# A change to a kernel

A Trainium2 kernel in raw Bass. Each change is traced through the code before it is run; then its result is given, and at the end why.

## The inputs

From the reference program:

~~~python
D_MODEL = 1024
BATCH = 1
SEQ = 256
DEPTH = 1
HEAD_DIM = 64
Q_BLOCK = 128
EPS = 1e-6
NEG = -1e30
FORCE_SCORE = 1e4
SB_HEADS = 8
SB_W = SB_HEADS * HEAD_DIM
NSA_HEADS = 8
NSA_GROUPS = 2
NSA_HPG = NSA_HEADS // NSA_GROUPS
NSA_W = NSA_HEADS * HEAD_DIM
NSA_KV_W = NSA_GROUPS * HEAD_DIM
CMP_LEN = 32
CMP_STRIDE = 16
SEL_BLOCK = 64
SEL_TOPN = 4
WINDOW = 256
HGRN_HEADS = 4
HGRN_DK = 128
HGRN_DV = 128
HGRN_K_W = HGRN_HEADS * HGRN_DK
HGRN_V_W = HGRN_HEADS * HGRN_DV
HGRN_CHUNK = 64
N_BRANCH = 3
IN_SPLITS = (SB_W, SB_W, SB_W, NSA_W, 6 * NSA_KV_W, 3 * NSA_HEADS, HGRN_K_W, HGRN_K_W, HGRN_V_W, HGRN_V_W, N_BRANCH * D_MODEL)
IN_WIDTH = sum(IN_SPLITS)
PEER_HEADS = 8
PEER_NKEYS = 128
PEER_EXPERTS = PEER_NKEYS * PEER_NKEYS
PEER_TOPK = 16
PEER_QDIM = 128
PEER_TOK_CHUNK = 128
DEPTH_2 = 2
N_A_LAYERS = DEPTH_2 // 2
N_B_LAYERS = DEPTH_2 - N_A_LAYERS
D_FF = 256 * ((8 * D_MODEL // 3 + 255) // 256)
CONV_WIDTH = 3
N_HEADS = D_MODEL // (2 * HEAD_DIM)
def setup_inputs(seed=0):
    out = dict(first_inputs(seed))
    for name, value in second_inputs(seed + 1).items():
        if name != "x":
            out[name + "_2"] = value
    return out
def setup_inputs(seed=0):
    import zlib
    import numpy as np
    out = dict(_drawn_inputs(seed))
    spreads = {}
    factors = {'norm_mix': 3.025,
     'norm_ffn': 15.169,
     'hgrn_norm': 6.316,
     'g_kv_2': 3.285,
     'g_subln_2': 50.901,
     'nsa_cmp_pe': 5.588}
    for name, (base, spread) in spreads.items():
        noise = np.random.default_rng([zlib.crc32(name.encode()), seed]).standard_normal(out[name].shape)
        drawn = base * np.exp(spread * noise) if base else spread * noise
        out[name] = jnp.asarray(drawn.astype(out[name].dtype))
    for name, factor in factors.items():
        out[name] = (out[name] * factor).astype(out[name].dtype)
    return out
~~~

## The kernel

This version passes the check below. Parts that the changes do not touch are left out, as marked.

~~~python
from contextlib import ExitStack
import concourse.bass as bass
import concourse.mybir as mybir
import numpy as np
F32, F32R = mybir.dt.float32, mybir.dt.float32r
U32 = mybir.dt.uint32
ALU = mybir.AluOpType
ACT = mybir.ActivationFunctionType
AX = mybir.AxisListType
P = 128
T, D = 256, 1024
TT = T // P
KD = D // P
# ... lines 14 to 21 left out
KEYS = (slice(0, P), slice(P, BW))
# ... lines 23 to 27 left out
F_FF = 2816
FF_STEPS = F_FF // 256
# ... lines 30 to 36 left out
ROW = 2 * D
# ... lines 38 to 43 left out
def plan_panels():
    plan = []
    def add(name, count, pieces=1, words=PANEL, banks=(0, 1), spare=0):
        for j in range(count):
            b = banks[j % len(banks)] if banks else None
            plan.append((name, pieces, words, b, (b is not None) + spare))
    add("sb", 6)
    add("nsa_q", 2, pieces=4)
    add("nsa_kv", 3)
    add("nsa_gate", 1, words=KD * N_GATES, banks=(1,))
    add("hg", 8, banks=(1,))
    for _ in range(3):
        add("merge", 4, banks=(1, 0))
        add("branch", 2, pieces=2, banks=())
    add("w_out", 4, banks=())
# ... lines 59 to 65 stand in the diff
        add(name, 1, banks=())
    ffn("ffn0")
    add("conv_in", 1, spare=1)
    add("conv_in", 1, banks=(2,))
    add("conv_in", 9, banks=(0, 1, 2))
    add("conv_out", 4, banks=())
    ffn("ffn1")
    add("kv", 1, spare=1)
    add("kv", 4)
    ffn("ffn2")
    add("q", 1, spare=1)
# ... lines 77 to 80 left out
PLAN = plan_panels()
NP = len(PLAN)
# ... lines 83 to 85 left out
BANK = [e[3] for e in PLAN]
WORDS = [e[2] for e in PLAN]
LANDED = [16 * sum(PLAN[q][1] for q in range(p % SLOTS, p + 1, SLOTS)) for p in range(NP)]
EVAC = [sum(e[4] for e in PLAN[:p]) for p in range(NP + 1)]
SPARE = {n: k for k, n in enumerate(["ffn0", "conv_in", "ffn1", "kv", "ffn2", "q", "ffn3"])}
XPOSE = [("mix", 4), ("hg", 2), ("diff", 4)]
XBASE = {n: sum(b for _, b in XPOSE[:k]) for k, (n, _) in enumerate(XPOSE)}
# ... lines 93 to 98 left out
TILE_AT = {n: KD * k for k, n in enumerate(["f0", "conv", "f1", "kv", "f2", "attn", "f3"])}
GAIN = {n: KD * j for n, j in (("f0", 0), ("conv", 2), ("f1", 4), ("f2", 6), ("attn", 8), ("f3", 10))}
CMP_AT = KD * 12
GAIN.update(mix=P, peer=P + KD, kv=P + 2 * KD)
TAPS = P + 3 * KD
GAIN["diff"] = TAPS + CONV_W * KD
KEYS_AT = GAIN["diff"] + 1
assert CMP_AT + CMP_LEN == P
NORMS = [("mix", 2, 1 / D, 1.0), ("hg", 8, 1 / 128, 1.0), ("peer", 2, 1 / D, 1.0), ("final", 2, 1 / D, 1.0),
# ... lines 108 to 111 left out
NIDX = {n: k for k, (n, *_) in enumerate(NORMS)}
HEAD_NORMS = ("hg", "diff")
POSTS = [("p0", "conv"), ("pc", "f1"), ("p1", "kv"), ("p2", "attn"), ("pa", "f3"), ("p3", None)]
POST_AT = {n: k for k, (n, _) in enumerate(POSTS)}
HALF_AT = {after: k for k, (_, after) in enumerate(POSTS) if after}
HALVES = 2
HALVED = ["peer"] + [n for pair in POSTS for n in pair if n]
SUMS = {n: sum(0 if m in HEAD_NORMS else HALVES if m in HALVED else 1 for m, *_ in NORMS[:k + 1]) for k, (n, *_) in enumerate(NORMS)}
SCALE = {n: scale / factor ** 2 for n, _, scale, factor in NORMS}
BIAS = {n: EPS / factor ** 2 for n, _, _, factor in NORMS}
# ... lines 122 to 124 left out
SUM_STEPS = [1 if n in ("pc", "pa") else 3 for n, _ in POSTS]
# ... lines 126 to 131 left out
def build(nc, io):
    ctx = ExitStack()
    with ctx:
        place = {}
        def sb(name, shape, dt=F32):
            place[name] = -(-nc.sbuf_base // 32) * 32
            return ctx.enter_context(nc.sbuf_tensor(name, shape, dt))
        def over(name, shape, at, skip=0, dt=F32):
            return nc.alloc_sbuf_tensor_at(name, shape, dt, offset=place[at] + skip)
        def sem(name):
            return ctx.enter_context(nc.semaphore(name))
        raw = [sb(f"raw{s}", [P, PANEL]) for s in range(SLOTS)]
        hi = [sb(f"hi{s}", [P, PANEL], F32R) for s in range(SLOTS)]
# ... lines 145 to 152 stand in the diff
        al = sb("al", [P, 2, T], F32R)
        ident = sb("ident", [P, P])
        cols = sb("cols", [P, KEYS_AT + PE_KEYS])
        rowbuf = sb("rowbuf", [P, 3, P])
        gb = sb("gb", [P, D])
        minus_half = sb("minus_half", [P, 16])
        slopes = sb("slopes", [P, 8])
        ss = sb("ss", [P, len(NORMS), 16])
        rstd = sb("rstd", [P, len(NORMS), 16])
        iota16 = sb("iota16", [P, PE_K])
        ARENA = 16968
        arena = sb("arena", [P, ARENA])
        top = [0]
        def carve(*shape, at=None, dt=None):
            n = int(np.prod(shape))
            a = top[0] if at is None else at
            top[0] = a + n
            assert top[0] <= ARENA, (top[0], ARENA)
            v = arena[:, a:a + n]
            if dt is not None:
                v = v.bitcast(dt)
            if len(shape) == 2:
                v = v.rearrange("p (a b) -> p a b", a=shape[0])
            if len(shape) == 3:
                v = v.rearrange("p (a b c) -> p a b c", a=shape[0], b=shape[1])
            return v
# ... lines 179 to 187 left out
        sb_u = [carve(BW) for _ in range(2)]
        sb_p = [carve(BW) for _ in range(2)]
        sb_e = [[carve(P + 1), carve(T + 1)] for _ in range(2)]
        sb_a = [carve(BW) for _ in range(2)]
        sb_pt = [carve(3, P) for _ in range(2)]
# ... lines 193 to 196 left out
        cmp_blk = [carve(2, CMP_LEN // 2, N_CMP) for _ in range(2)]
# ... lines 198 to 207 left out
        n_sc = [carve(BW) for _ in range(4)]
        n_pt = [carve(3, P) for _ in range(4)]
# ... lines 210 to 220 left out
        m_t = carve(KD, T, at=mixer_base - CMP_LEN * HD)
        m_tmp = [carve(4, T, at=nsa_base + 4 * T * half) for half in range(2)]
        top[0] = 0
        late = [(FIRST["ffn0"] + j) % SLOTS for j in (1, 2)]
        home = [carve(ROW) for _ in range(6)]
# ... lines 226 to 232 stand in the diff
        q_last = home[4]
        xt = home[5].rearrange("p (k t) -> p k t", k=KD)
        assert len(rows) == PE_K and place["ol"] == place["oh"] + 4 * 3 * PAIRS * T and place["al"] == place["ah"] + 4 * 2 * T
        diag = over("diag", [P, DIAGS, P], "ah")[:, :, :]
        pe_sc = carve(2, PE_HEADS, PE_KEYS)
# ... lines 238 to 250 left out
        idx_now = sb("idx_now", [P, PE_K], U32)
        top[0] = 0
        spare_raw = carve(PANEL)
        spare_hi, spare_lo = (over(f"spare_{w}", [P, PANEL], "arena", 4 * top[0] + 4 * PANEL * j, F32R)[:, :] for j, w in enumerate(("hi", "lo")))
# ... lines 255 to 260 stand in the diff
        lam_in, lam_dot, lam_exp, lam = carve(4, HD), carve(2), carve(2), carve(1)
        stage_base = top[0] = -(-top[0] // 8) * 8
        cv_b, cv_c, cv_z = carve(2, T), carve(2, T), carve(2, T)
        cv_u = carve(2, T + CONV_W - 1)
        cv_tok = [carve(TT, PC) for _ in range(2)]
        top[0] = stage_base
        kvh, kvl = (over(f"kv{w}", [P, KD, T], "arena", 4 * top[0] + 4 * KD * T * j, F32R)[:, :, :] for j, w in enumerate("hl"))
# ... lines 268 to 270 left out
        df_sc = [carve(BW) for _ in range(4)]
        df_pt = [carve(3, P) for _ in range(2)]
        df_k = over("df_k", [P, DIFF_HEADS, T], "oh", 4 * D)[:, :, :]
        df_v = over("df_v", [P, TT, D], "ol", 4 * D)[:, :, :]
        df_o = xn[:, :, :]
        fh, fl = oh[:, 0, 0:2, :], ol[:, 0, 0:2, :]
        yh = oh[:, :, :, :].rearrange("p b k t -> p (b k) t")[:, 0:KD, :]
        yl = ol[:, :, :, :].rearrange("p b k t -> p (b k) t")[:, 0:KD, :]
        PS = ctx.enter_context(nc.psum_tensor("ps", [P, 4, 512], F32))
        ACC = ctx.enter_context(nc.psum_tensor("acc", [P, 4, 512], F32))
        def bank(b):
            return PS[:, b, :] if b < 4 else ACC[:, b - 4, :]
# ... lines 283 to 294 left out
        panel_used = sem("panel_used")
        evacuated = sem("evacuated")
# ... lines 297 to 331 left out
        out_summed, x_added = sem("out_summed"), sem("x_added")
        q_rows, q_turned, xt_ready = sem("q_rows"), sem("q_turned"), sem("xt_ready")
        q_last_ready, q_done, q_copied = sem("q_last_ready"), sem("q_done"), sem("q_copied")
        pe_chain, idx_ready, idx_copied = sem("pe_chain"), sem("idx_ready"), sem("idx_copied")
        row_landed = [sem(f"row_landed{k}") for k in range(PE_K)]
# ... lines 337 to 342 stand in the diff
        df_exp, df_mixed, df_turned, df_pt_ready = sem("df_exp"), sem("df_mixed"), sem("df_turned"), sem("df_pt_ready")
        df_out, df_o_ready = sem("df_out"), sem("df_o_ready")
        def wait(eng, s, value):
            if not isinstance(value, int) or value > 0:
                eng.wait_ge(s, value)
        def along(table, p, m=0, i=0):
            return table[p] + i * (table[p + m] - table[p]) if m else table[p]
# ... lines 350 to 364 left out
        def _(sp):
# ... lines 366 to 376 left out
            for j in range(2):
                wait(sp, lo_done, p - (SLOTS - 1))
                dst = raw[p % SLOTS][:, :].rearrange("p (k q d) -> p k q d", k=KD, q=4)
# ... lines 380 to 412 left out
            sp.dma_start(q_last.rearrange("p (k n) -> p k n", k=KD), rows_1024(io["peer_w_q"][0], 3 * PC)).then_inc(q_last_ready, 16)
            def load_spare(s, src):
# ... lines 415 to 418 left out
                sp.dma_start(spare_raw.rearrange("p (k n) -> p k n", k=KD), src).then_inc(spare_ready, 16)
            def load_ffn(f, s, following):
                l, k = f // 2, f % 2
                gate, up, down = (io[f"w_ffn_{n}_2"][l, k] for n in ("gate", "up", "down"))
# ... lines 423 to 427 left out
                if f == 0:
                    sp.wait_ge(panel_used, p0 - (SLOTS - 1))
                load(p0, column(gate, 0))
                if f == 0:
                    load_spare(s, column(up, 0))
                with sp.Fori(1, FF_STEPS) as i:
                    load(p0 + 1, column(gate, i), 3, i - 1)
                    load(p0 + 2, column(up, i), 3, i - 1)
# ... lines 436 to 438 left out
                load(p0 + 3 * FF_STEPS - 2, down_rows(FF_STEPS - 1))
# ... lines 440 to 472 left out
        def _(pool):
# ... lines 474 to 486 left out
            def norm_tile(name, t):
                k = NIDX[name]
                _, w, scale, factor = NORMS[k]
                c = slice(t * w // TT, (t + 1) * w // TT)
# ... lines 491 to 554 left out
            def gather(n):
                pool.wait_ge(idx_ready, n + 1)
                for r in range(GROUPS):
                    if isinstance(n, int) and r == 0:
                        pool.wait_ge(panel_used, FIRST["peer_q"])
                    if isinstance(n, int) and r == 1:
                        norm_tile("peer", 1)
                    if isinstance(n, int) and r == EARLY:
                        pool.wait_ge(panel_used, FIRST["ffn0"])
# ... lines 564 to 595 left out
            pool.wait_ge(evacuated, EVAC[FIRST["o"]])
# ... lines 597 to 609 left out
        def _(act):
            def split(p, m=0, i=0):
                s = p % SLOTS
                act.wait_ge(raw_ready[s], along(LANDED, p, m, i))
                wait(act, panel_used, p + m * i - (SLOTS - 1))
                nc.scalar.activation(hi[s][:, 0:WORDS[p]], raw[s][:, 0:WORDS[p]], ACT.Copy).then_inc(hi_done, 1)
            def evac(p, out, func=ACT.Copy, scale=1.0, in_=None, m=0, i=0):
                act.wait_ge(panel_used, p + m * i + 1)
                nc.scalar.activation(out, bank(BANK[p]) if in_ is None else in_, func, scale=scale).then_inc(evacuated, 1)
# ... lines 619 to 670 left out
            def step_nsa(p):
# ... lines 672 to 676 left out
                else:
                    k_, v_ = ((n_ksel, n_vsel), (n_kwin, n_vwin))[p - c0 - 1]
                    act.wait_ge(panel_used, p + 1)
                    b = bank(BANK[p])
                    nc.scalar.activation(k_, b[:, 0:T], ACT.Copy)
                    nc.scalar.activation(v_, b[:, T:2 * T].rearrange("p (t n) -> p t n", t=TT), ACT.Copy).then_inc(evacuated, 1)
# ... lines 683 to 704 left out
            evac(g0, gate_rows[0:N_GATES], func=ACT.Sigmoid, in_=bank(BANK[g0])[0:N_GATES, 0:T])
            act.wait_ge(gate_turned, 1)
            nc.scalar.activation(n_gate, bank(BANK[g0])[:, T:T + TT * N_GATES].rearrange("p (t n) -> p t n", t=TT), ACT.Copy).then_inc(gate_ready, 1)
# ... lines 708 to 800 left out
            for p in range(m0 + 4, FIRST["w_out"]):
                split(p + 2)
                if BANK[p] is not None:
# ... lines 804 to 806 left out
            for n, f in enumerate((slice(0, 4), slice(4, 6), slice(6, 8))):
                act.wait_ge(m_added, 3 + n)
                nc.scalar.activation(xh[:, f, :], m_t[:, f, :], ACT.Copy).then_inc(m_hi, 1)
# ... lines 810 to 812 left out
            act.wait_ge(panel_used, FIRST["w_out"])
            nc.scalar.activation(wo_hi, raw[p % SLOTS][:, :], ACT.Copy).then_inc(hi_done, 1 + 4)
            def square_rows(t):
                k = NIDX["peer"]
                for b in range(HALVES):
                    act.wait_ge(x_added, HALVES * t + b + 1)
                    half = slice(b * 512, (b + 1) * 512)
# ... lines 820 to 855 left out
            def weights(n):
                for r in range(GROUPS):
                    own = slice(r * GROUP, (r + 1) * GROUP)
# ... lines 859 to 871 left out
            def turn_tile(name, t, out=xh):
                for g, ks in enumerate(TILE_KS):
                    if name in TURN_AT:
                        act.wait_ge(tile_turned[t], TURN_AT[name] + g + 1)
                    else:
                        act.wait_ge(tile_lo[t], TILE_AT[name] - KD + ks[-1] + 1)
                    for k in ks:
                        c = GAIN[name] + k
                        nc.scalar.activation(out[:, k, t * P:(t + 1) * P], turned_tile(t, k), ACT.Copy, scale=cols[:, c:c + 1]).then_inc(tile_hi[t], 1)
            def split_spare(s):
                act.wait_ge(spare_ready, 16 * (s + 1))
                wait(act, spare_used, s)
                nc.scalar.activation(spare_hi, spare_raw, ACT.Copy).then_inc(spare_hi_done, 1)
# ... lines 885 to 916 stand in the diff
                k, after = NIDX[name], dict(POSTS)[name]
                n = X_AT[name]
                half = [slice(b * 512, (b + 1) * 512) for b in range(HALVES)]
                def square(t, b):
                    act.wait_ge(*sums[t][b])
# ... lines 922 to 952 left out
            def down_sums(name, f):
                return [[(sum_ready, SUM_AT[name] + 1), (sum_ready, SUM_AT[name] + 2)],
                        [(sum_ready, SUM_AT[name] + 3), (panel_used, FIRST[f"ffn{f}"] + 3 * FF_STEPS - 1)]]
            def project_sums(name, stage):
                p = FIRST[stage]
                return [[(panel_used, p + 2), (sum_ready, SUM_AT[name] + 1)], [(panel_used, p + 2), (panel_used, p + 4)]]
# ... lines 959 to 966 left out
            act.wait_ge(panel_used, p0 + 1)
# ... lines 968 to 972 left out
            for w, out in enumerate((cv_b, cv_c)):
                act.wait_ge(tok_turned, w + 1)
                nc.scalar.activation(out.rearrange("p f t -> p (f t)"), bank(w), ACT.Copy).then_inc(evacuated, 1)
# ... lines 976 to 995 left out
            def evac_v(j, b):
                nc.scalar.activation(df_v[:, :, j * PC:(j + 1) * PC], bank(b).rearrange("p (t n) -> p t n", t=TT), ACT.Copy).then_inc(evacuated, 1)
# ... lines 998 to 1000 left out
            act.wait_ge(panel_used, p0 + 1)
# ... lines 1002 to 1007 left out
            act.wait_ge(panel_used, p0 + 2)
# ... lines 1009 to 1011 left out
            act.wait_ge(panel_used, p0 + 3)
# ... lines 1013 to 1023 left out
            nc.scalar.activation(flat_k(1), bank(1), ACT.Copy).then_inc(evacuated, 1)
# ... lines 1025 to 1062 left out
            turn("diff", xh, "diff")
# ... lines 1064 to 1070 left out
        def _(dve):
# ... lines 1072 to 1081 left out
            def square(rows, dump, out):
                return v.scalar_tensor_tensor(out=dump, in0=rows, scalar=1.0, in1=rows, op0=ALU.mult, op1=ALU.mult, accum_out=out)
# ... lines 1084 to 1089 left out
            def turn(name, out_hi, out_lo, gain):
                for b in range((SEND[name] - SBASE[name]) // 2):
                    dve.wait_ge(turned_hi, SBASE[name] + 2 * b + 2)
                    src = (PS if name == "diff" else ACC)[:, b, :].rearrange("p (k t) -> p k t", k=2)
# ... lines 1094 to 1106 left out
            turn("mix", xh, xl, "mix")
# ... lines 1108 to 1110 left out
            def compressed():
                dve.wait_ge(evacuated, EVAC[FIRST["nsa_kv"] + 1])
                half = CMP_STRIDE // 2
                for g in range(2):
                    own = slice(g * HD, (g + 1) * HD)
# ... lines 1116 to 1286 left out
            def merged_low(f, n):
                dve.wait_ge(m_hi, n)
                v.tensor_tensor(xl[:, f, :], m_t[:, f, :], xh[:, f, :].bitcast(F32), ALU.subtract).then_inc(m_lo, 1)
            def merged(u):
                b, half = divmod(u, 2)
                dve.wait_ge(panel_used, m0 + MERGE_STEP * b + 4 + half + 1)
# ... lines 1293 to 1314 left out
            for p in range(m0 + 4, FIRST["w_out"]):
# ... lines 1316 to 1320 left out
                if p == m0 + 2 * MERGE_STEP + 4:
                    merged_low(slice(0, 4), 1)
# ... lines 1323 to 1328 left out
            def add_output(t):
                for b in range(HALVES):
                    if t:
                        dve.wait_ge(panel_used, FIRST["w_out"] + 2 * (b + 1))
# ... lines 1333 to 1336 left out
            def scale_rows(t):
                dve.wait_ge(x_added, HALVES * (t + 1))
                dve.wait_ge(rstd_ready[t], NIDX["peer"] + 1)
                for b in range(HALVES):
                    half = slice(b * 512, (b + 1) * 512)
# ... lines 1342 to 1373 left out
            def best_keys(n, t, h):
                then, sync, done = best_links(n, 0)
                scores = PS[:, :, :].rearrange("p (a g) (h k) -> p a (g h) k", a=2, h=PE_HEADS // 2) if t else pe_sc
                own = scores[:, :, bass.ds(h, 1), :].rearrange("p a h k -> p a (h k)")
                if isinstance(n, int) and n == 0:
                    own = PS[:, 0:2, 0:PE_KEYS]
# ... lines 1380 to 1422 left out
            def dots(n, t, r):
                for k in range(r * GROUP, (r + 1) * GROUP):
                    dve.wait_ge(row_landed[k], 16 * (n + 1))
                    v.scalar_tensor_tensor(out=rows[k][:, 0:D], in0=rows[k][:, 0:D], scalar=1.0, in1=xn[:, t, :], op0=ALU.mult, op1=ALU.mult,
                                           accum_out=pe_h[:, k:k + 1]).then_inc(u_used, 1)
            def weigh(n, r):
                own = slice(r * GROUP, (r + 1) * GROUP)
# ... lines 1430 to 1465 left out
            dve.wait_ge(panel_used, FIRST["ffn0"])
# ... lines 1467 to 1472 left out
            def turn_tile(name, t, out_hi=xh, out_lo=xl, groups=range(len(TILE_KS))):
                own = slice(t * P, (t + 1) * P)
# ... lines 1475 to 1501 left out
                dve.wait_ge(rstd_ready[t], k + 1)
                v.tensor_scalar(xn[:, t, :], x[:, t, :], rstd[:, k, t:t + 1], None, ALU.mult).then_inc(rows_ready[t], 1)
            turn_tile("f0", 0, groups=(2,))
            turn_tile("f0", 1)
            split_spare(SPARE["ffn0"])
# ... lines 1507 to 1536 stand in the diff
                product(p0 + 2, i, 3, i - 1)
                rest(i, fh, fl)
                if last + 1 < NP:
                    split(last + 1)
            def post(name, between=None, out_hi=xh, out_lo=xl):
                k, after = NIDX[name], dict(POSTS)[name]
                u, n = GAINS_AT[name], X_AT[name]
                half = [slice(b * 512, (b + 1) * 512) for b in range(HALVES)]
# ... lines 1545 to 1586 left out
            def conv(j):
# ... lines 1588 to 1595 left out
                dve.wait_ge(evacuated, along(EVAC, p0 + 1, 3, j))
                dve.wait_ge(panel_used, p0 + 3 * j + 2)
                v.tensor_tensor(cv_u[:, :, CONV_W - 1:], cv_c, bank(2).rearrange("p (f t) -> p f t", f=2), ALU.mult).then_inc(evacuated, 1)
                dve.wait_ge(evacuated, along(EVAC, p0 + 2, 3, j))
                wait(dve, cv_lo, j)
                tap = lambda w, f: cols[:, bass.ds(2 * j + (TAPS + w * KD + f), 1)]
# ... lines 1602 to 1686 left out
            for t in range(TT):
                own = slice(t * DIFF_HEADS, (t + 1) * DIFF_HEADS)
# ... lines 1689 to 1691 left out
            turn("diff", xh, xl, "diff")
# ... lines 1693 to 1698 left out
        def _(pe):
            def mm(out, l, r, first, last):
                return nc.tensor.matmul(out, l, r, start=first, stop=last)
            def begin(p, m=0, i=0):
                pe.wait_ge(lo_done, p + m * i + 1)
                if BANK[p] is not None:
                    wait(pe, evacuated, along(EVAC, p, m, i) - 1)
            def exact3(out, lh, ll, rh, rl, first, last):
                mm(out, lh, rh, first, False)
                mm(out, lh, rl, False, False)
                return mm(out, ll, rh, False, last)
            def views(p, kt):
                if p is None:
                    return [w.rearrange("p (k n) -> p k n", k=kt) for w in (spare_hi, spare_lo)]
                if p == FIRST["w_out"] + 3:
                    return [w.rearrange("p (k n) -> p k n", k=kt) for w in (wo_hi, wo_lo)]
                s = p % SLOTS
                return [w[s][:, :WORDS[p]].rearrange("p (k n) -> p k n", k=kt) for w in (hi, lo)]
            def feature_tile(p, f, out, kt=KD, rh=xh, rl=xl, stream=None):
                wh, wl = views(p, kt)
                c = slice(f * P, (f + 1) * P)
                for k in range(kt):
# ... lines 1721 to 1725 left out
                    last = exact3(out, wh[:, k, c], wl[:, k, c], rh[:, k, :], rl[:, k, :], k == 0, k == kt - 1)
                return last
            def token_tile(p, t, out, c=slice(0, PC), lh=xh, ll=xl, ks=range(KD), stream=None):
                wh, wl = views(p, KD)
                r = slice(t * P, (t + 1) * P)
# ... lines 1731 to 1737 left out
            def panel_a(p, m=0, i=0, stream=None, rh=xh, rl=xl):
                begin(p, m, i)
                for f in range(2):
                    last = feature_tile(p, f, bank(BANK[p])[:, f * T:(f + 1) * T], rh=rh, rl=rl, stream=None if f else stream)
                last.then_inc(panel_used, 1)
            def panel_b(p, m=0, i=0, n=PC, lh=xh, ll=xl):
# ... lines 1744 to 1746 left out
                last.then_inc(panel_used, 1)
# ... lines 1748 to 1767 left out
            def fill(p, parts=(0, 1)):
                if 0 in parts:
                    pe.wait_ge(lo_done, p + 1)
                    wait(pe, evacuated, EVAC[p] - (0 if h0 <= p <= m0 else 1))
# ... lines 1772 to 1781 left out
                if 1 in parts:
                    last.then_inc(panel_used, 1)
# ... lines 1784 to 1787 left out
            def sb_pair(i):
                j = 3 * (i // 2)
                pe.wait_ge(evacuated, EVAC[j + 1] + 1)
# ... lines 1791 to 1807 left out
                pe.wait_ge(evacuated, EVAC[j + 2] + 1)
                wait(pe, o_lo, i)
                for a in range(2):
# ... lines 1811 to 1815 left out
                    mm(bank(3)[r, P:T], sb_v[:, 1, val], sb_pt[a][:, 2, :], False, True).then_inc(sb_out, 1)
# ... lines 1817 to 1820 left out
            wh, wl = views(g0, KD)
            for k in range(KD):
                last = exact3(bank(BANK[g0])[0:N_GATES, 0:T], wh[:, k, :], wl[:, k, :], xh[:, k, :], xl[:, k, :], k == 0, k == KD - 1)
            last.then_inc(panel_used, 1)
# ... lines 1825 to 1838 left out
            pe.wait_ge(evacuated, EVAC[g0])
# ... lines 1840 to 1844 left out
            for g in range(2):
                if g:
                    pe.wait_ge(evacuated, EVAC[h0])
# ... lines 1848 to 1875 left out
            def nsa_sum(h, i, a):
                pe.wait_ge(n_pt_ready, 8 * i + 8)
                r = slice(a * HD, (a + 1) * HD)
                for t in range(TT):
                    out = bank(2)[r, t * P:(t + 1) * P]
                    mm(out, vc[0:CPAD, a, :], n_ptc[0:CPAD, a, t, :], True, False)
                    for br, val in enumerate((n_vsel, n_vwin)):
                        pt = n_pt[2 * br + a]
                        for s in range(t + 1):
                            last = mm(out, val[:, s, r], pt[:, t + s, :], False, br == 1 and s == t)
# ... lines 1886 to 1900 left out
            def hg_head(i):
                if i == 0:
                    pe.wait_ge(o_lo, 2 * PAIRS)
                for l in range(LEVELS):
                    pe.wait_ge(h_lev, 18 * i + 2 * l + 2)
                    for t in range(TT):
                        c = slice(t * P, (t + 1) * P)
                        mm(ACC[:, 2 * t + l // 4, (l % 4) * P:(l % 4 + 1) * P], k_lev[:, l, c], q_lev[:, l, c], True, True)
                pe.wait_ge(h_lev, 18 * i + 18)
                wait(pe, h_cross, i)
                mm(bank(3)[:, 0:P], k_x, q_x, True, True).then_inc(h_scored, 1)
                fill(m0 + 2 + i // 2, (i % 2,))
                wait(pe, h_o_ready, i)
                for t in range(TT):
                    pe.wait_ge(h_masked, 2 * i + t + 1)
                    out = bank(2)[:, t * P:(t + 1) * P]
                    for l in range(LEVELS):
                        last = mm(out, a_m[t][:, l, :], hg_i[:, t, i * P:(i + 1) * P], l == 0, l == LEVELS - 1 and t == 0)
                pe.wait_ge(h_cross, i + 1)
                mm(out, a_x, hg_i[:, 0, i * P:(i + 1) * P], False, True).then_inc(h_out, 1)
            for i in range(HG_HEADS):
                hg_head(i)
            def branch(p):
                b, half = (p - m0) // MERGE_STEP, (p - m0) % MERGE_STEP - 4
                begin(p)
# ... lines 1926 to 1928 left out
                last.then_inc(panel_used, 1)
            for p in range(m0 + 4, FIRST["w_out"]):
                if BANK[p] is not None:
# ... lines 1932 to 1940 left out
            def out_tile(j, t, ks=range(KD)):
                return token_tile(w0 + j, t, bank(2 * t + j // 2)[:, j % 2 * PC:(j % 2 + 1) * PC], ks=ks)
            def turn_rows(t, g):
# ... lines 1944 to 1947 left out
                for k in range(4):
                    c = slice((4 * g + k) * P, (4 * g + k + 1) * P)
                    last = nc.tensor.transpose(bank((0 if t else 4) + g)[:, k * P:(k + 1) * P], xn[:, t, c], ident[:, :])
                last.then_inc(q_turned, 1)
            def query(t, h):
# ... lines 1953 to 1958 left out
                w = (raw[(q0 + j) % SLOTS][:, :] if j < 3 else q_last).rearrange("p (k n) -> p k n", k=KD)
                wait(pe, q_copied, n - 1)
                for k in range(KD):
                    if k % 4 == 0:
                        pe.wait_ge(xt_ready, 2 * t + k // 4 + 1)
                    last = mm(bank(6 + n % 2)[:, 0:P], w[:, k, f * P:(f + 1) * P], xt[:, k, t * P:(t + 1) * P], k == 0, k == KD - 1)
                last.then_inc(q_done, 1)
            def scores(t, h, out):
                pe.wait_ge(q_copied, PE_HEADS * t + h + 1)
                for a in range(2):
                    r = slice(a * HD, (a + 1) * HD)
                    last = mm(out[a], pe_q[r, h, t * P:(t + 1) * P], cols[r, KEYS_AT:KEYS_AT + PE_KEYS], True, True)
# ... lines 1971 to 1974 left out
            def later_scores(h):
                last = scores(1, h, [PS[:, 2 * a + h // 4, h % 4 * P:(h % 4 + 1) * P] for a in range(2)])
                if h % 2:
                    last.then_inc(panel_used, 1)
            pe.wait_ge(evacuated, EVAC[w0])
            for j in range(4):
                begin(w0 + j)
# ... lines 1982 to 1989 left out
            out_tile(0, 1).then_inc(panel_used, 1)
# ... lines 1991 to 1998 left out
            out_tile(1, 1, range(6, 8)).then_inc(panel_used, 1)
            out_tile(2, 1).then_inc(panel_used, 1)
            out_tile(3, 1).then_inc(panel_used, 1)
# ... lines 2002 to 2015 left out
            for t in range(TT):
                def expert_sums(n, first=False, final=False):
                    for k in range(PE_K):
                        pe.wait_ge(diag_ready, PE_K * n + k + 1)
                        pe.wait_ge(row_landed[k], 16 * (n + 1))
                        for half in range(2):
                            last = mm(ACC[:, 2 * t + half, :], diag[:, k % DIAGS, :], rows[k][:, D + half * 512:D + (half + 1) * 512],
# ... lines 2023 to 2029 left out
            def turn_tile(name, t):
# ... lines 2031 to 2033 left out
                for ks in TILE_KS:
                    for k in ks:
                        if k == KD // 2 and name in HALF_AT:
# ... lines 2037 to 2039 left out
            def begin_spare(p, s):
                pe.wait_ge(spare_lo_done, s + 1)
                wait(pe, evacuated, EVAC[p])
            def first_pair(stage, stream, lh=xh, ll=xl):
# ... lines 2044 to 2046 left out
                for t in range(TT):
                    if stream in TURN_AT:
                        turn_tile(stream, t)
                    if not t:
                        begin(p)
                    last = tile(0, t)
                    if t:
                        last.then_inc(panel_used, 1)
# ... lines 2055 to 2063 left out
            def ffn(f, stream):
                p0 = FIRST[f"ffn{f}"]
                def down_part(p, t, half, u=(ah, al), first=False, final=False):
                    wh, wl = views(p, 2)
                    for k in range(2):
                        c, w = slice(t * P, (t + 1) * P), slice(half * 512, (half + 1) * 512)
                        last = exact3(ACC[:, 2 * t + half, :], u[0][:, k, c], u[1][:, k, c], wh[:, k, w], wl[:, k, w],
                                      first and k == 0, final and k == 1)
                    return last
                def down(p, i, m=0, r=0, first=False):
                    begin(p, m, r)
                    pe.wait_ge(ff_lo, FF_STEPS * f + i + 1)
                    for t in range(TT):
# ... lines 2077 to 2100 stand in the diff
                    down_part(p + 2, 0, half)
                begin(p + 3)
                pe.wait_ge(ff_lo, FF_STEPS * (f + 1))
                for half in range(2):
                    down_part(p + 3, 0, half, u=(fh, fl), final=True).then_inc(sum_ready, 1)
                for half in range(2):
                    last = down_part(p + 2, 1, half)
                last.then_inc(panel_used, 1)
                down_part(p + 3, 1, 0, u=(fh, fl), final=True).then_inc(sum_ready, 1)
                down_part(p + 3, 1, 1, u=(fh, fl), final=True).then_inc(panel_used, 1)
            def project(name, lh, ll, late=None, stream=None):
                p = FIRST[name]
                def tile(j, t, ks=range(KD), stream=None):
                    return token_tile(p + j, t, ACC[:, 2 * t + j // 2, j % 2 * PC:(j % 2 + 1) * PC], lh=lh, ll=ll, ks=ks, stream=stream)
                begin(p)
                early = 0
                if late is not None:
                    early = KD - 2
# ... lines 2119 to 2121 left out
                for t in range(TT):
                    last = tile(0, t, range(early, KD), stream)
                last.then_inc(panel_used, 1)
                begin(p + 1)
                for t in range(TT):
                    last = tile(1, t)
                last.then_inc(panel_used, 1)
                begin(p + 2)
                tile(2, 0)
                begin(p + 3)
                tile(3, 0).then_inc(sum_ready, 1)
                tile(2, 1).then_inc(panel_used, 1)
                tile(3, 1).then_inc(panel_used, 1)
# ... lines 2135 to 2138 left out
            for f in range(2):
                last = feature_tile(p0 + 1, f, bank(2)[:, f * T:(f + 1) * T])
                if f:
                    last.then_inc(panel_used, 1)
# ... lines 2143 to 2149 left out
            with pe.Fori(1, 4) as j:
                for w in range(3):
                    panel_a(p0 + 2 + w, 3, j - 1)
# ... lines 2153 to 2159 left out
            for j in (3, 4):
                panel_a(p0 + j, rh=kvh, rl=kvl)
            ffn(2, "f2")
            p0 = FIRST["q"]
            panel_a(p0, rh=kvh, rl=kvl)
# ... lines 2165 to 2170 left out
            for j in range(4):
                panel_a(p0 + 1 + j, stream=None if j else "attn")
            def diff_scores(h, b):
                pe.wait_ge(df_staged, 2 * h + 2)
                for c in range(2):
                    u, r = 2 * b + c, slice(c * HD, (c + 1) * HD)
                    wait(pe, df_max, 2 * h - 3 + c)
                    for t in range(TT):
                        last = mm(bank(4 + u)[:, KEYS[t]], df_qs[r, b, t * P:(t + 1) * P], df_ks[r, b, 0:(t + 1) * P], True, True)
# ... lines 2180 to 2186 left out
            def diff_values(h, b):
# ... lines 2188 to 2191 left out
                mm(out[:, 0:P], df_pt[b][:, 0, :], val(0), True, True)
                mm(out[:, P:2 * P], df_pt[b][:, 1, :], val(0), True, False)
                mm(out[:, P:2 * P], df_pt[b][:, 2, :], val(1), False, True).then_inc(df_out, 1)
# ... lines 2195 to 2206 left out
            project("o", xh, xl, stream="diff")
            ffn(3, "f3")
def kernel(**inputs):
# ... lines 2210 to 2214 left out
    for name, a in inputs.items():
        a = np.ascontiguousarray(a)
        arrays[f"in_{name}"] = a
        io[name] = nc.dram_tensor(f"in_{name}", a.shape, mybir.dt.from_np(a.dtype), kind="ExternalInput").ap()
    io["out"] = nc.dram_tensor("out_0", (1, T, D), F32, kind="ExternalOutput").ap()
# ... lines 2220 to 2222 left out
~~~

## The check

Each version is built for the chip and then run in the instruction-level simulator with its race detector on. The run must end, and the outputs must be finite and agree with the reference within bounds. A version can fail by a data race, a semaphore race, a deadlock, NaN or inf, wrong values, a read of memory that it has not written, or a refusal by the build. The simulator fills memory that was never written with NaN and refuses most reads of bytes that still belong to an earlier tile. The race detector takes semaphore waits and drains, with what follows from them, as order. Queue order serves between TensorE's matmuls and transposes, except in the row-tile case below; on another engine it does not order a compute instruction's write after an earlier compute instruction's read, whatever the distance. It also counts as data races, when nothing orders them, two engines on one PSUM bank and 32-partition quadrant, reads included; two matmuls from different row tiles of one tiling mode into one bank and quadrant; and two Pool instructions in which different Q7 cores both read or both write the same 16 partitions, the cores being counted from each operand's start partition. A wait on an engine's compute instruction covers its earlier compute instructions. Most reads of SBUF or PSUM bytes last written under another tensor's name are refused, padding included.

## Change 1, to the kernel above

~~~diff
--- before.py
+++ after.py
@@ -59,7 +59,7 @@
     add("peer_q", 3, banks=())
     add("peer_q", 1, pieces=0, banks=())
     def ffn(name):
-        add(name, 1, spare=1)
+        add(name, 1)
         for _ in range(1, FF_STEPS):
             add(name, 2)
             add(name, 1, banks=())
@@ -145,8 +145,8 @@
         lo = [sb(f"lo{s}", [P, PANEL], F32R) for s in range(SLOTS)]
         x = sb("x", [P, TT, D])
         xn = sb("xn", [P, TT, D])
-        xh = sb("xh", [P, KD, T], F32R)
-        xl = sb("xl", [P, KD, T], F32R)
+        xboth = sb("xboth", [P, KD, 2, T], F32R)
+        xh, xl = xboth[:, :, 0, :], xboth[:, :, 1, :]
         oh = sb("oh", [P, 3, PAIRS, T], F32R)
         ol = sb("ol", [P, 3, PAIRS, T], F32R)
         ah = sb("ah", [P, 2, T], F32R)
@@ -226,7 +226,7 @@
         rows = [over(f"rows{j}", [P, ROW], "oh", 4 * ROW * j)[:, :] for j in range(3)]
         rows += home[1:4]
         rows += [over(f"rows_{w}{s}", [P, ROW], f"{w}{s}")[:, :] for w in ("hi", "lo") for s in late]
-        rows += [over(f"rows_{w}", [P, ROW], w)[:, :] for w in ("xh", "xl")]
+        rows += [over(f"rows_x{j}", [P, ROW], "xboth", 4 * ROW * j)[:, :] for j in range(2)]
         rows += [home[4], home[5], raw[late[0]][:, :], home[0]]
         EARLY = 3
         wo_hi, wo_lo = (over(f"wo_{w}", [P, PANEL], o, 0, F32R)[:, :] for w, o in (("hi", "oh"), ("lo", "ol")))
@@ -255,6 +255,7 @@
         carve(2 * PANEL)
         ff_at = top[0]
         ff_s, ff_a = carve(2, T), carve(2, T)
+        ff_x = [carve(2, T) for _ in range(2)]
         sq_dump = carve(4, 512, at=ff_at)
         causal = carve(len(BLOCKS), P)
         df_mx, df_sum, df_r = carve(4, TT), carve(4, TT), carve(4, TT)
@@ -337,6 +338,7 @@
         u_used, v_used, diag_ready = sem("u_used"), sem("v_used"), sem("diag_ready")
         best_ready, exp_done, gelu_done, act_ready = sem("best_ready"), sem("exp_done"), sem("gelu_done"), sem("act_ready")
         ff_hi, ff_lo = sem("ff_hi"), sem("ff_lo")
+        ff_cross, ff_silu, ff_done = sem("ff_cross"), sem("ff_silu"), sem("ff_done")
         cv_pad, cv_chain, cv_y, cv_hi, cv_lo = sem("cv_pad"), sem("cv_chain"), sem("cv_y"), sem("cv_hi"), sem("cv_lo")
         lam_loaded, lam_dots, lam_exped = sem("lam_loaded"), sem("lam_dots"), sem("lam_exped")
         df_staged, df_scored, df_chain, df_max = sem("df_staged"), sem("df_scored"), sem("df_chain"), sem("df_max")
@@ -885,32 +887,42 @@
             def ffn(f, following=None):
                 p0 = FIRST[f"ffn{f}"]
                 last = p0 + 3 * FF_STEPS - 2
-                def silu(p, m=0, r=0):
+                def cross(p, up, m=0, r=0):
                     act.wait_ge(panel_used, p + m * r + 1)
-                    act.wait_ge(evacuated, along(EVAC, p, m, r))
-                    nc.scalar.activation(ff_s.rearrange("p f t -> p (f t)"), bank(BANK[p]), ACT.Silu).then_inc(evacuated, 1)
-                def upper(p, down_done, m=0, r=0, out=ah[:, :, :]):
-                    act.wait_ge(evacuated, along(EVAC, p, m, r) + 2)
+                    act.wait_ge(evacuated, along(EVAC, p, m, r) - 1)
+                    nc.scalar.activation(ff_x[up], PS[:, 2 * up:2 * up + 2, T:2 * T], ACT.Copy).then_inc(ff_cross, 1)
+                def silu(p, i, m=0, r=0):
+                    act.wait_ge(evacuated, along(EVAC, p, m, r) + 1)
+                    act.wait_ge(ff_done, FF_STEPS * f + i)
+                    nc.scalar.activation(ff_s, ff_s, ACT.Silu).then_inc(ff_silu, 1)
+                def upper(i, down_done, out=ah[:, :, :]):
+                    act.wait_ge(ff_done, FF_STEPS * f + i + 1)
                     act.wait_ge(panel_used, down_done)
                     nc.scalar.activation(out, ff_a, ACT.Copy).then_inc(ff_hi, 1)
                 split(p0 + 1)
-                silu(p0)
+                act.wait_ge(panel_used, p0 + 1)
+                act.wait_ge(evacuated, EVAC[p0])
+                nc.scalar.activation(ff_s.rearrange("p f t -> p (f t)"), bank(0), ACT.Silu).then_inc(evacuated, 1)
                 split(p0 + 2)
                 act.wait_ge(ff_turned, f + 1)
                 nc.scalar.activation(ah.rearrange("p f t -> p (f t)"), bank(3), ACT.Copy).then_inc(ff_hi, 1)
                 with act.Fori(1, FF_STEPS - 1) as i:
                     split(p0 + 3, 3, i - 1)
+                    cross(p0 + 1, 0, 3, i - 1)
                     split(p0 + 4, 3, i - 1)
-                    silu(p0 + 1, 3, i - 1)
+                    silu(p0 + 1, i, 3, i - 1)
+                    cross(p0 + 2, 1, 3, i - 1)
                     split(p0 + 5, 3, i - 1)
-                    upper(p0 + 1, p0 + 4 + 3 * (i - 1), 3, i - 1)
+                    upper(i, p0 + 4 + 3 * (i - 1))
                 i = FF_STEPS - 1
                 split(p0 + 3, 3, i - 1)
+                cross(p0 + 1, 0, 3, i - 1)
                 split(p0 + 4, 3, i - 1)
+                silu(p0 + 1, i, 3, i - 1)
                 if following is not None:
                     split_spare(following)
-                silu(p0 + 1, 3, i - 1)
-                upper(p0 + 1, p0, 3, i - 1, fh)
+                cross(p0 + 2, 1, 3, i - 1)
+                upper(i, p0, fh)
                 if last + 1 < NP:
                     split(last + 1)
             def post(name, sums, between=None, out=xh):
@@ -1507,30 +1519,36 @@
             def ffn(f, following=None):
                 p0 = FIRST[f"ffn{f}"]
                 last = p0 + 3 * FF_STEPS - 2
+                def gate_sum(i):
+                    dve.wait_ge(ff_cross, 2 * ((FF_STEPS - 1) * f + i) - 1)
+                    v.tensor_tensor(ff_s, PS[:, 0:2, 0:T], ff_x[0], ALU.add).then_inc(evacuated, 1)
                 def product(p, i, m=0, r=0):
-                    dve.wait_ge(evacuated, along(EVAC, p, m, r))
-                    dve.wait_ge(panel_used, p + m * r + 1)
-                    wait(dve, ff_lo, FF_STEPS * f + i)
-                    v.tensor_tensor(ff_a.rearrange("p f t -> p (f t)"), ff_s.rearrange("p f t -> p (f t)"), bank(BANK[p]), ALU.mult)\
-                        .then_inc(evacuated, 1)
+                    dve.wait_ge(ff_cross, 2 * ((FF_STEPS - 1) * f + i))
+                    v.tensor_tensor(ff_x[1], PS[:, 2:4, 0:T], ff_x[1], ALU.add).then_inc(evacuated, 1)
+                    dve.wait_ge(evacuated, along(EVAC, p, m, r) + 1)
+                    dve.wait_ge(ff_silu, (FF_STEPS - 1) * f + i)
+                    dve.wait_ge(ff_lo, FF_STEPS * f + i)
+                    v.tensor_tensor(ff_a, ff_s, ff_x[1], ALU.mult).then_inc(ff_done, 1)
                 def rest(i, up=ah[:, :, :], out=al[:, :, :]):
                     dve.wait_ge(ff_hi, FF_STEPS * f + i + 1)
                     v.tensor_tensor(out, ff_a, up.bitcast(F32), ALU.subtract).then_inc(ff_lo, 1)
                 split(p0 + 1)
                 dve.wait_ge(evacuated, EVAC[p0] + 1)
                 dve.wait_ge(spare_used, SPARE[f"ffn{f}"] + 1)
-                v.tensor_tensor(ff_a.rearrange("p f t -> p (f t)"), ff_s.rearrange("p f t -> p (f t)"), bank(1), ALU.mult).then_inc(evacuated, 1)
+                v.tensor_tensor(ff_a.rearrange("p f t -> p (f t)"), ff_s.rearrange("p f t -> p (f t)"), bank(1), ALU.mult).then_inc(ff_done, 1)
                 split(p0 + 2)
                 dve.wait_ge(ff_hi, FF_STEPS * f + 1)
                 v.tensor_tensor(al.rearrange("p f t -> p (f t)"), bank(3), ah.bitcast(F32).rearrange("p f t -> p (f t)"), ALU.subtract).then_inc(ff_lo, 1)
                 with dve.Fori(1, FF_STEPS - 1) as i:
                     split(p0 + 3, 3, i - 1)
+                    gate_sum(i)
                     split(p0 + 4, 3, i - 1)
                     product(p0 + 2, i, 3, i - 1)
                     split(p0 + 5, 3, i - 1)
                     rest(i)
                 i = FF_STEPS - 1
                 split(p0 + 3, 3, i - 1)
+                gate_sum(i)
                 split(p0 + 4, 3, i - 1)
                 if following is not None:
                     split_spare(following)
@@ -2077,24 +2095,40 @@
                         for half in range(2):
                             last = down_part(p, t, half, first=first)
                     last.then_inc(panel_used, 1)
+                def wide(p, up, m=0, r=0, second=None):
+                    begin(p, m, r)
+                    wh, wl = views(p, KD)
+                    for h in range(2):
+                        if h and second:
+                            pe.wait_ge(*second)
+                        out, c = bank(2 * up + h), slice(h * P, (h + 1) * P)
+                        for k in range(KD):
+                            both = xboth[:, k, :, :].rearrange("p a t -> p (a t)")
+                            if k < KD - 1:
+                                mm(out, wh[:, k, c], both, k == 0, False)
+                                mm(out[:, 0:T], wl[:, k, c], xh[:, k, :], False, False)
+                            else:
+                                mm(out[:, 0:T], wl[:, k, c], xh[:, k, :], False, False)
+                                last = mm(out, wh[:, k, c], both, False, True)
+                    last.then_inc(panel_used, 1)
                 first_pair(f"ffn{f}", stream)
-                panel_a(p0 + 1)
-                pe.wait_ge(evacuated, EVAC[p0] + 2)
+                wide(p0 + 1, 0, second=(ff_done, FF_STEPS * f + 1))
+                pe.wait_ge(ff_done, FF_STEPS * f + 1)
                 rows = ff_a.rearrange("p f t -> p (f t)")
                 for j in range(2):
                     for t in range(TT):
                         last = nc.tensor.transpose(bank(3)[:, j * T + t * P:j * T + (t + 1) * P],
                                                    rows[:, t * PC + j * P:t * PC + (j + 1) * P], ident[:, :])
                 last.then_inc(ff_turned, 1)
-                panel_a(p0 + 2)
+                wide(p0 + 2, 1, second=(ff_lo, FF_STEPS * f + 1))
                 down(p0 + 3, 0, first=True)
                 with pe.Fori(2, FF_STEPS - 1) as i:
-                    panel_a(p0 + 1, 3, i - 1)
-                    panel_a(p0 + 2, 3, i - 1)
+                    wide(p0 + 1, 0, 3, i - 1)
+                    wide(p0 + 2, 1, 3, i - 1)
                     down(p0 + 3, i - 1, 3, i - 1)
                 p = p0 + 3 * FF_STEPS - 5
-                panel_a(p)
-                panel_a(p + 1)
+                wide(p, 0)
+                wide(p + 1, 1)
                 begin(p + 2)
                 pe.wait_ge(ff_lo, FF_STEPS * (f + 1) - 1)
                 for half in range(2):
~~~

### Trace

1. The diff, hunk by hunk.
- `plan_panels`: the first ffn panel loses `spare=1`, so each ffn's EVAC table drops by one after p0.
- `xh`, `xl` become strided halves of `xboth` [P, 8, 2, 256]; the two expert `rows` tiles move onto `xboth`.
- `ff_x`, two [2, T] arena tiles, and semaphores `ff_cross`, `ff_silu`, `ff_done` are added.
- ACT: `cross` copies columns T:2T of banks 0-1 or 2-3 to `ff_x`; `silu` works in place on `ff_s`; `upper` waits on `ff_done`.
- DVE: `gate_sum` and `product` add PSUM columns 0:T to `ff_x`; products increment `ff_done`.
- PE: `wide` replaces `panel_a`, with 512-column matmuls into two banks per panel.

2. Space and aliases. `xboth` is 8·2·256·4 = 16384 bytes, the former two tiles together. `rows_x{j}` takes 8192 bytes at 0 and 8192, exactly filling it. In the arena, `ff_s`, `ff_a` and the two `ff_x` are 4·512 = 2048 words from `ff_at`. `sq_dump = carve(4, 512, at=ff_at)` covers the same 2048 words and sets `top` to the same end as before. Nothing grows. `ff_x` now lies under `sq_dump`, yet the post squares wait for sums that follow the last `ff_lo`, hence the last product.

3. Operands of `wide`. `xboth[:, k]` flattens to 512 contiguous F32R columns, and the output is one full bank, within the Trainium skill's limit of one 2 KiB bank per matmul. At k = 0 the wide matmul opens the bank; later matmuls accumulate on set bits. Columns 0:T gain wh·xh + wl·xh, and T:2T gain wh·xl; the sum is the old `exact3`. `gate_sum` has one PSUM input and one SBUF input, which is legal.

4. EVAC with numbers. Let E = EVAC[p0]. Now `add(name, 1)` takes `banks[0]` = 0 and counts 1, so EVAC[p0+1] = E+1, EVAC[p0+2] = E+2, EVAC[p0+3] = E+3, EVAC[p0+4] = E+3. The increments are: E+1 by the first Silu, which reads bank 0; E+2 by `gate_sum(1)`; E+3 by the up-add of trip 1; E+4 by `gate_sum(2)`. The first product, reading bank 1, now counts on `ff_done`. Totals agree with the plan: 1 + 2·10 = 21.

5. Middle trip, banks 0-1. For i = 2, `wide(p0 + 1, 0, 3, 1)` is panel p0+4. `begin` waits for EVAC-1 = E+2, which is `gate_sum(1)`, and that waited for the gate `cross`. Both readers of banks 0-1 are covered. The up panel p0+5 waits E+4-1 = E+3, the up-add of trip 1. Trip i = 10 keeps the same pattern.

6. First trip, bank 0. Does the same `begin` cover the Silu? `wide(p0 + 1, 0, second=(ff_done, FF_STEPS * f + 1))` calls `begin(p0+1)`, which runs `wait(pe, evacuated, along(EVAC, p, m, i) - 1)`: E+1-1 = E. Before the change EVAC[p0+1] was E+2 and this wait was E+1, the Silu's increment. Now it only asks for the evacuations that preceded p0. The removed spare therefore removed this protection.

7. Could another wait restore it? For h = 0, `second` is skipped (`if h and second`), so `mm(bank(0), ..., k == 0, False)` is issued straight after `begin`. The other wait in `begin` is `lo_done` at p0+2, produced by DVE's `split(p0 + 1)`. DVE does that before `dve.wait_ge(evacuated, EVAC[p0] + 1)`. Its matching ACT `split(p0 + 1)` also stands before `nc.scalar.activation(ff_s..., bank(0), ACT.Silu)`. Neither implies that the Silu has read bank 0.

8. Could `first_pair` supply the order? Its tail is left out. `begin_spare` waits `EVAC[p]`; with p = p0 that is E. Calling it with p0+1 would, in the passing code, have waited for E+2, which included the product of the spare's own output, so p0+1 is not its argument. The spare tiles make PE busy longer, but that duration is no order. On the printed lines nothing makes PE wait for the Silu.

9. The result of that pair: the Silu reads all 512 columns of bank 0 on all quadrants, while PE's next matmuls write the same bank. The Trainium skill says that two engines on one bank and quadrant collide and are not arbitrated. The bank 1 half, by contrast, waits for `ff_done` 11f+1, the first product's read, and is closed.

10. Banks 2-3 at trip 1. `wide(p0+2)` waits E+1. Bank 3 holds the transposed product, read by ACT and DVE; `second=(ff_lo, FF_STEPS * f + 1)` follows the subtract, which itself waited on `ff_hi`. Closed.

11. `ff_x` reuse. `cross(.., 0)` at trip i waits for E+2(i-1), the previous `gate_sum`. `cross(.., 1)` waits only for the previous up-add, which leaves the later multiplication reading `ff_x[1]`. But the preceding ACT `silu` waits `ff_done` 11f+i, the previous multiplication, so this is safe.

12. `ff_s` reuse on DVE: does `gate_sum(i)` write after the multiplication's read? It waits for `ff_cross`, and ACT issued that cross after `upper(i-1)`, which waited `ff_done` 11f+i. At i = 1 ACT waited on `ff_turned`, which PE raised after `ff_done` 11f+1. Ordered in both cases.

13. Counts: `ff_cross` makes 20 per ffn, matching 2·(10f+i); `ff_silu` 10; `ff_done` 11. DVE's wait at EVAC[p0+2]+1 = E+3 is its own up-add. No cycle appears: ACT's cross waits for its own panel's `wide` on PE, and of DVE's work cross and silu need only what is earlier.

14. Weighing: new arithmetic, space and the steady-state semaphores hold. The certain fault comes at the first `wide` of the first ffn: bank 0 is rewritten with no wait on the Silu that reads it. The race detector goes by order rather than timing, so a data race on PSUM is expected before any wrong value; only an unseen wait in the tail of `first_pair` could avert it.

Verdict before the run: it fails with a data race (chance of passing: 7 in 100).

### Result

The version failed with a data race.

~~~text
PsumBankConflict: PSUM bank conflict (core 0): PE WRITE(ps) and the earlier Activation READ(ps) both use PSUM bank 0, partitions 0-31, and nothing orders them: the earlier instruction is Activation instruction #631 and engine PE is only synchronized with Activation instructions through #630.
Prior Instruction I-1771 : ACT Activation wait:S[evacuated]>=32 out=[dt.float32@arena_set+6144:[[16968, 128], [1, 512]]] in=[dt.float32@ps_set:[[2048, 128], [1, 512]], 0, 1, 0] func=ActivationFunctionType.Silu  update:S[evacuated]++1
Current Instruction I-9237 :  PE Matmult wait:S[evacuated]>=32 out=[dt.float32@ps_set:[[2048, 128], [1, 512]]] in=[dt.float32r@xboth_set:[[4096, 128], [1, 512]], dt.float32r@hi2_set:[[2048, 128], [1, 128]]] start_tensor_calc=True stop_tensor_calc=False tile_size=(128, 128) tile_position=(0, 0) 
~~~

## Trying a fix

Step 6 found it: the Silu, Activation #631, waits `evacuated` >= 32 and makes 33; PE's first `wide` matmul into bank 0 also waits for only 32. PE needs 33, `EVAC[p0] + 1`; an explicit wait suits the new 21-count plan, where restoring `spare=1` would not.

~~~diff
--- before.py
+++ after.py
@@ -2113,4 +2113,5 @@
                     last.then_inc(panel_used, 1)
                 first_pair(f"ffn{f}", stream)
+                pe.wait_ge(evacuated, EVAC[p0] + 1)
                 wide(p0 + 1, 0, second=(ff_done, FF_STEPS * f + 1))
                 pe.wait_ge(ff_done, FF_STEPS * f + 1)
~~~

The wait stands after `first_pair`, whose panel the Silu needs, and before `wide(p0 + 1, 0)`, so no cycle arises, and all four ffns share it. It restores the count that `begin` gave before the change. The next increment, by `gate_sum(1)`, follows a `cross` that needs this `wide`. The plan stays at 21. The remaining risk is a later fault hidden behind this one, perhaps in left-out uses of banks 2 and 3 or of `sq_dump`. Chance of passing: 84 in 100.

The patched version passed the check.

The pass confirms that the added wait orders the Silu's read of bank 0 before the first `wide`, and it uncovered no second fault; the patched version was not run on a chip. The patch cures the fault. It adds no more order than the shared bank needs and keeps the whole change. Four ffns run the one line, and the printed code shows no other place to mend.

## Why change 1 failed

The check, and the Trainium skill's PSUM page, do not allow two engines on one PSUM bank and quadrant without order. In the passing kernel `spare=1` made the table entry for `p0 + 1` E+2, so the `- 1` in `begin` left the Silu's own increment as the count that PE waited for.

A chip could give wrong results too (not run). The Trainium skill's PSUM page says such accesses raise `PSUM_COLLISION` and mostly give colliding reads wrong data; without overlap, the matmul could still overwrite the gate sums before they are read.

The trace in hindsight. Steps 6 and 7 decided the case, and both hold: the count that `begin` asks for had dropped by one, and neither `second` nor `lo_done` stands in for it.

Step 8 had to leave open the left-out tail of `first_pair`. The message settles that doubt, since it finds PE synchronized only with the Activation instructions before the Silu.

The patched version keeps the lines of the change and adds one wait, and the simulator found no fault in the steady-state reuse of `ff_s`, `ff_x` and banks 0 to 3.

To carry over. When a change alters an entry of a cumulative evacuation table, recompute every wait whose count is taken from the table, and check that each matmul that rewrites a bank is still ordered, by that wait or by another, after the other engines' earlier accesses to the bank.
